# A change to a kernel

A Trainium2 kernel in raw Bass. Each change is traced through the code before it is run; then its result is given, and at the end why.

## The inputs

From the reference program:

~~~python
D_MODEL = 1024
BATCH = 1
SEQ = 256
DEPTH = 4
CHUNK = 64
QBLOCK = 128
ROPE_THETA = 10000.0
EPS = 1e-6
N_MIXERS = 3
N_A = (DEPTH + 2) // 3
N_B = (DEPTH + 1) // 3
N_C = DEPTH // 3
A_WIDTH = D_MODEL
CONV_WIDTH = 3
B_HEADS = 16
B_HEAD_DIM = 64
B_WIDTH = B_HEADS * B_HEAD_DIM
IDX_HEADS = 8
IDX_DIM = 64
IDX_ROPE_DIM = 32
TOPK_MAX = 256
B_IN_COLS = 4 * B_WIDTH + IDX_HEADS * IDX_DIM + IDX_DIM + IDX_HEADS
C_HEADS = 16
C_Q_LORA = 384
C_KV_LORA = 256
C_NOPE = 64
C_ROPE = 32
C_V = 64
C_QK = C_NOPE + C_ROPE
C_WIDTH = C_HEADS * C_V
C_IN_COLS = C_Q_LORA + C_KV_LORA + C_ROPE + C_WIDTH
DEPTH_2 = 2
N_MIXERS_2 = 2
EXPAND = 2
D_INNER = EXPAND * D_MODEL
POOL_WINDOWS = (2, 4, 8, 16)
N_POOL_GROUPS = len(POOL_WINDOWS)
POOL_GROUP_DIM = D_INNER // N_POOL_GROUPS
SB_HEADS = 16
SB_QK_DIM = 64
SB_V_DIM = D_INNER // SB_HEADS
SB_QK_WIDTH = SB_HEADS * SB_QK_DIM
Q_BLOCK = 128
RMS_EPS = 1e-6
N_POOL_LAYERS = (DEPTH_2 + 1) // 2
N_SB_LAYERS = DEPTH_2 // 2
def setup_inputs(seed=0):
    out = dict(first_inputs(seed))
    for name, value in second_inputs(seed + 1).items():
        if name != "x":
            out[name + "_2"] = value
    return out
def setup_inputs(seed=0):
    import zlib
    import numpy as np
    out = dict(_drawn_inputs(seed))
    spreads = {}
    factors = {'b_norm': 2.781,
     'b_q_norm': 8.0,
     'b_k_norm': 8.0,
     'c_norm': 8.0,
     'c_q_lat_norm': 8.0,
     'c_kv_lat_norm': 8.0,
     'c_q_norm': 8.0,
     'c_k_norm': 8.0,
     'norm_g_2': 4.042,
     'pool_scale_2': 7.192,
     'norm_f_2': 2.712}
    for name, (base, spread) in spreads.items():
        noise = np.random.default_rng([zlib.crc32(name.encode()), seed]).standard_normal(out[name].shape)
        drawn = base * np.exp(spread * noise) if base else spread * noise
        out[name] = __import__('jax').numpy.asarray(drawn.astype(out[name].dtype))
    for name, factor in factors.items():
        out[name] = (out[name] * factor).astype(out[name].dtype)
    return out
~~~

## The kernel

This version passes the check below. Parts that the changes do not touch are left out, as marked.

~~~python
from contextlib import ExitStack
import numpy as np
import concourse.bass as bass
from concourse import mybir
F32 = mybir.dt.float32
F32R = mybir.dt.float32r
I32 = mybir.dt.int32
ACT = mybir.ActivationFunctionType
ALU = mybir.AluOpType
ds = bass.ds
P = 128
D = 1024
T = 256
NK = D // P
NT = T // P
SLOT = 4096
# ... lines 17 to 21 left out
HEADS = 16
# ... lines 23 to 26 left out
A0, B0, C0, A1, P0, S0, END = 0, 10, 22, 36, 46, 62, 78
G_A, G_CW, G_CB, G_B, G_C, G_N2, G_NF = 0, 16, 64, 80, 88, 96, 112
G_QL, G_KVL, G_BQ, G_BK, G_CQ, G_CK, G_PS = 120, 123, 125, 126, 127, 128, 129
G_COLS = 145
C_ID, C_ONE, C_TRI, C_RB, C_RI, C_SEL1, C_SEL2, C_INV = 0, 128, 256, 384, 512, 640, 671, 701
C_COLS = 703
def shape_constants():
    c = np.zeros((P, C_COLS), np.float32)
# ... lines 35 to 37 left out
    for col, block, half, used in ((C_RB, 64, 32, 64), (C_RI, 64, 16, 32)):
        for b in range(0, P, block):
            for i in range(half):
                c[b + i + half, col + b + i] = -1.0
                c[b + i, col + b + i + half] = 1.0
# ... lines 43 to 56 left out
    head_sel = np.repeat(np.eye(HEADS), 64, 1).astype(np.float32)
    return c, chunk, stick, count.reshape(1, 4 * T), head_sel
class Chain:
    def __init__(self, eng, sem):
        self.eng, self.sem, self.n, self.reg, self.per = eng, sem, 0, None, 0
# ... lines 62 to 67 left out
    def enter(self, reg, first, per):
        self.reg, self.per, self.n, self.start = reg, per, self.n - first * per, self.n
    def leave(self, trips):
        self.reg, self.n = None, self.start + trips * self.per
def build(nc, a, out):
    ctx = ExitStack()
    with ctx:
        base = [16512]
        def at(name, shape, dt, offset):
            return nc.alloc_sbuf_tensor_at(name, shape, dt, offset=offset)
        def put(name, shape, dt=F32):
# ... lines 79 to 81 left out
            return at(name, shape, dt, offset)
        raw = [put(f"raw{i}", [P, SLOT]) for i in range(2)]
        whi = [put(f"whi{i}", [P, SLOT], F32R) for i in range(2)]
        wlo = [put(f"wlo{i}", [P, SLOT], F32R) for i in range(2)]
# ... lines 86 to 90 left out
        sqx = at("sqx", [P, 2 * NK, T], F32, xh_at)
        sqy = at("sqy", [P, 2 * NK, T], F32, yh_at)
        arena_at = base[0]
        arena = put("arena", [P, 48, T])
        tile_bytes = 4 * T
        y2h = at("y2h", [P, NK, T], F32R, arena_at)
        y2l = at("y2l", [P, NK, T], F32R, arena_at + 8 * tile_bytes)
        ySh = at("ySh", [P, NK, T], F32R, arena_at + 32 * tile_bytes)
        ySl = [at(f"ySl{i}", [P, 4, T], F32R, arena_at + 8 * i * tile_bytes) for i in range(2)]
# ... lines 100 to 105 stand in the diff
        vB = at("vB", [P, NT, 1024], F32, arena_at + 16 * tile_bytes)
        vC = at("vC", [P, NT, 1024], F32, arena_at + 32 * tile_bytes)
        vS = at("vS", [P, NT, 2048], F32, arena_at + 16 * tile_bytes)
        score = at("score", [P, W384], F32, arena_at + 37 * tile_bytes)
        relu = [at(f"relu{i}", [P, W384], F32, arena_at + 37 * tile_bytes + 4 * W384 * (i + 1)) for i in range(2)]
        head_sel = at("head_sel", [HEADS, 64 * HEADS], F32, arena_at + 42 * tile_bytes)
        head_selr = at("head_selr", [HEADS, 64 * HEADS], F32R, arena_at + 42 * tile_bytes)
        yrow = at("yrow", [P, NT, D], F32, arena_at + 16 * tile_bytes)
        count = at("count", [P, 4 * T], F32, arena_at + 43 * tile_bytes)
        cst = put("cst", [P, C_COLS])
        ident, ones, tri = (cst[:, c:c + P] for c in (C_ID, C_ONE, C_TRI))
        rotB, rotI = cst[:, C_RB:C_RB + P], cst[:, C_RI:C_RI + P]
# ... lines 118 to 124 left out
        wi = put("wi", [P, NT, 8])
# ... lines 126 to 129 left out
        sin_part = [at(f"sin_part{i}", [P, 2, T], F32, work_at + 8 * T * i) for i in range(2)]
        fh = at("fh", [HEADS, T], F32R, work_at + 16 * W384)
        fl = at("fl", [HEADS, T], F32R, work_at + 20 * W384)
        fac = put("fac", [P, 6, NT * HEADS])
# ... lines 134 to 138 left out
        acc = ctx.enter_context(nc.psum_tensor("acc", [P, 4, 512], F32))
        aux = ctx.enter_context(nc.psum_tensor("aux", [P, 4, 512], F32))
        sems = {}
        def sem(name):
            if name not in sems:
                sems[name] = ctx.enter_context(nc.semaphore(name))
            return sems[name]
        landed = [sem("landed0"), sem("landed1")]
        hi_ready, lo_ready = sem("hi_ready"), sem("lo_ready")
        unit_done = sem("unit_done")
        block = ctx.enter_context(nc.Block())
        def acc_tile(s, n):
            return acc[:, 2 * s + n // 2, (n % 2) * T:(n % 2) * T + T]
# ... lines 152 to 166 left out
        for first in (A0 + 8, B0 + 10, C0 + 12, A1 + 8):
            shapes[first] = shapes[first + 1] = (4, 1024)
        for first in (P0 + 12, S0 + 12):
            for u in range(first, first + 4):
# ... lines 171 to 173 left out
        def half_cut(u):
            k, c = unit_shape(u)
            return (k + 1) // 2 * c, k * c
        FILLERS = (("v", 1), ("z", 1), ("z", 2), ("v", 2), ("z", 3), ("v", 3))
        FILL = [(f, 4 * half, 4) for f in range(6) for half in range(2)]
        FILLED = (2, 4, 6, 8, 10, 12)
        def free_slot(eng, u):
            eng.wait_ge(lo_ready, 2 * u - 2)
        @block.sync
        def _(sp):
            def load(u, pieces):
                if u >= 2:
                    free_slot(sp, u)
                for dst, src in pieces:
                    sp.dma_start(dst, src).then_inc(landed[u % 2], 16)
            def slot(u, k, c):
                return raw[u % 2][:, 0:k * c].rearrange("p (k c) -> p k c", k=k)
            def rows(w, k0, k, c0, c):
                return w.rearrange("(k p) c -> p k c", p=P)[:, k0:k0 + k, c0:c0 + c]
            def plain(u, w, k0, c0):
                k, c = unit_shape(u)
                if k % 4 == 0:
                    cuts = [(i * k // 4, k // 4, 0, c) for i in range(4)]
                else:
                    cuts = [(0, k, i * c // 4, c // 4) for i in range(4)]
                load(u, [(slot(u, k, c)[:, ka:ka + kn, ca:ca + cn], rows(w, k0 + ka, kn, c0 + ca, cn))
# ... lines 200 to 205 stand in the diff
                        sp.wait_ge(lo_ready, guard)
                    for s in range(4):
# ... lines 208 to 249 stand in the diff
            u, dst = B0 + 1, slot(B0 + 1, 8, 136)
            load(u, [(dst[:, :, 0:64], rows(w, 0, 8, 4608, 64)), (dst[:, :, 64:128], rows(w, 0, 8, 4608, 64)),
                     (dst[:, 0:4, 128:136], rows(w, 0, 4, 4672, 8)), (dst[:, 4:8, 128:136], rows(w, 4, 4, 4672, 8))])
            for n in range(8):
                plain(B0 + 2 + n, w, 0, 512 * n)
# ... lines 255 to 279 left out
            for t in range(NT):
                sp.wait_ge(sem("row_ready"), t + 1)
                sp.wait_ge(sem("row_ready_v"), t + 1)
                sp.dma_start(out[0, t * P:(t + 1) * P, :], yrow[:, t, :]).then_inc(sem("stored"), 16)
            sp.wait_ge(sem("stored"), 16 * NT)
        @block.scalar
# ... lines 286 to 296 stand in the diff
                if q % 2:
                    ins.then_inc(hi_ready, 1)
# ... lines 299 to 305 stand in the diff
                if 1 in part:
                    split_half(u % 2, cut, end)
            def renorm(m, gain):
                if gain is not None:
                    for n in range(NK):
# ... lines 311 to 322 stand in the diff
                        .then_inc(sem("sq_ready"), 1)
            def root(m):
                act.wait_ge(sem("ms_ready"), m + 1)
                A(rT[:, 2:4], rT[:, 0:2], ACT.Sqrt).then_inc(sem("sd_ready"), 1)
            def y_high(count, dst, src):
                act.wait_ge(sem("y_ready"), count)
                A(dst, src, ACT.Copy).then_inc(sem("yh_ready"), 1)
            y_count = [0]
            def conv_layer(u0, m):
                cgS, zr, sz, yA = (arena[:, n, :] for n in (10, 12, 14, 17))
# ... lines 333 to 343 stand in the diff
                ky = 0 if m == 0 else 8
                for b in range(2):
                    step(b, 0, b, u0 + b)
                with act.Fori(1, 4) as i:
                    for b in range(2):
                        step(b, i, i * 2 + b, i * 2 + (u0 + b))
                y_count[0] += 8
                split(u0 + 10)
            renorm(0, G_A)
            split(1)
            root(0)
            conv_layer(A0, 0)
            def sines(tables, done):
                act.wait_ge(sem("angle_ready"), done)
                for n in tables:
                    A(table[:, n, :], work[:, n, 0:T], ACT.Sin).then_inc(sem("table_ready"), 1)
            sines((2, 3), 2)
            renorm(1, G_B)
# ... lines 362 to 366 left out
            def take_heads(u, rows, squares, t, gain):
                act.wait_ge(unit_done, u + 1)
                src = acc[rows, 2 * (u % 2):2 * (u % 2) + 2, :].rearrange("p b (n t) -> p (b n) t", n=2)
                A(squares, src, ACT.Square)
                A(arena[rows, t:t + 4, :], src, ACT.Copy, scale=G[rows, gain:gain + 1]).then_inc(sem("qk_raw"), 1)
            def head_root(n, dst):
                act.wait_ge(sem("hms_ready"), n)
                A(dst, mean, ACT.Sqrt).then_inc(sem("hsd_ready"), 1)
            def factor_high(n, src):
                act.wait_ge(sem("f_psum"), n)
                A(fh[:, :], src, ACT.Copy).then_inc(sem("fh_ready"), 1)
            ALL, K4, Q4, K64 = slice(0, P), slice(64, 96), slice(0, 96), slice(0, 64)
            take_heads(B0 + 2, ALL, sqy[:, 0:4, :], 0, G_BQ)
            split(B0 + 4)
            for h in range(8):
# ... lines 382 to 384 left out
                A(relu[h % 2][:, :], aux[:, h % 2, 0:W384], ACT.Relu).then_inc(sem("idx_relu"), 1)
                if h == 1:
                    take_heads(B0 + 3, ALL, sqy[:, 4:8, :], 4, G_BQ)
            split(B0 + 5)
            take_heads(B0 + 4, ALL, sqy[:, 8:12, :], 8, G_BK)
            split(B0 + 6)
            take_heads(B0 + 5, ALL, sqy[:, 12:16, :], 12, G_BK)
            head_root(1, fq)
            split(B0 + 7)
            act.wait_ge(sem("sel_in"), 16)
            A(head_selr[:, :], head_sel[:, :], ACT.Copy).then_inc(sem("sel_ready"), 1)
            A(ident16[:, :], ident[0:HEADS, 0:HEADS], ACT.Copy).then_inc(sem("sel_ready"), 1)
            def values(v, u, n, s):
                act.wait_ge(unit_done, u + 1)
                for t in range(NT):
                    A(v[:, t, 512 * n:512 * n + 512], acc[:, 2 * s + t, :], ACT.Copy,
# ... lines 401 to 407 left out
            def silu(t, n, count):
                act.wait_ge(sem("z_raw"), count)
                A(arena[:, t:t + n, :], arena[:, t:t + n, :], ACT.Silu).then_inc(sem("z_ready"), 1)
# ... lines 411 to 413 left out
            def softmax_heads(layer, last_out):
# ... lines 415 to 417 left out
                for i in range(HEADS + 2):
                    if i < HEADS:
                        L, st = logit_buf(i)
                        act.wait_ge(sem("logits"), h0 + i + 1)
                        A(L[:, 0:P], L[:, 0:P], ACT.Exp, bias=st[:, 0:1], scale=nfq[:, i:i + 1], accum_out=st[:, 2:3])\
                            .then_inc(sem("exp_ready"), 1)
                        A(L[:, P:W384], L[:, P:W384], ACT.Exp, bias=st[:, 1:2], scale=nfq[:, HEADS + i:HEADS + i + 1],
                          accum_out=st[:, 3:4]).then_inc(sem("exp_ready"), 1)
                    if 2 <= i <= HEADS + 1:
# ... lines 427 to 430 left out
                        A(work[:, 2 + h % 2, :], aux[:, 2 + h % 2, 0:W384], ACT.Copy)\
# ... lines 432 to 438 left out
            def latents(u, n0, count):
# ... lines 440 to 445 left out
                A(arena[:, 8 + n0:8 + n0 + count, :], src[:, 0:count, :], ACT.Square).then_inc(sem("lat_sq"), 1)
# ... lines 447 to 452 left out
            A(arena[K4, 13, :], arena[K4, 38, :], ACT.Square).then_inc(sem("lat_sq"), 1)
            act.wait_ge(sem("lms_ready"), 1)
            A(cf[:, LFAC:LFAC + 4], cf[:, LMEAN:LMEAN + 4], ACT.Sqrt).then_inc(sem("lsd_ready"), 1)
# ... lines 456 to 460 left out
            for n in range(4):
# ... lines 462 to 469 left out
                A(sqx[K64, 4 * n:4 * n + 4, :], src, ACT.Square).then_inc(sem("k_sq"), 1)
                split(C0 + 6 + n)
            act.wait_ge(sem("ssq_heads"), 3)
            for n in range(4):
                take_heads(C0 + 8 + n, Q4, sqx[Q4, 4 * n:4 * n + 4, :], 4 * n, G_CQ)
# ... lines 475 to 483 left out
            renorm(3, G_A + 8)
# ... lines 485 to 487 left out
            renorm(4, G_N2)
            split(P0 + 1)
            root(4)
            for i, (kind, g) in enumerate(POOL_UNITS):
                if kind == "x":
                    split(P0 + i + 2)
                elif kind == "z":
                    split(P0 + i + 2)
                    act.wait_ge(sem("z_raw"), 4 + g + 1)
                    A(arena[:, 39:43, :], arena[:, 39:43, :], ACT.Silu).then_inc(sem("z_ready"), 1)
                else:
                    y_count[0] += 1
                    dst = (yh if g < 2 else y2h)[:, 4 * (g % 2):4 * (g % 2) + 4, :]
                    y_high(y_count[0], dst, arena[:, 39:43, :])
                    split(P0 + i + 2)
                if (kind, g) in (("z", 0), ("mix", 0), ("mix", 1), ("mix", 2)):
                    n = g + (kind == "mix")
                    act.wait_ge(sem("pooled"), n + 1)
                    A(ph[:, :, :], pad[2][:, :, 16:16 + T], ACT.Copy).then_inc(sem("ph_ready"), 1)
# ... lines 507 to 509 left out
            renorm(5, G_N2 + 8)
# ... lines 511 to 520 left out
            for i in range(HEADS + 1):
# ... lines 522 to 525 left out
                if i < HEADS:
                    z, l = work[:, i % 2, :], work[:, 2 + i % 2, :]
                    act.wait_ge(sem("zs_ready"), i + 1)
                    me.link(A(l, z, ACT.Abs))
                    me.link(A(l, l, ACT.Exp, scale=-1.0))
                    A(l, l, ACT.Ln, bias=1.0).then_inc(sem("ln_ready"), 1)
                if i < 14:
                    split_quarter(S0 + 7 + i // 2, i % 2 * 2)
                if 1 <= i <= HEADS:
# ... lines 535 to 538 left out
                    A(work[:, 4 + h % 2, :], work[:, h % 2, :], ACT.Exp).then_inc(sem("a_ready"), 1)
# ... lines 540 to 550 left out
            for t in range(NT):
                act.wait_ge(sem("out_psum"), 2 * t + 1)
                A(yrow[:, t, 0:512], acc[:, 2 * t, :], ACT.Copy, scale=rT[:, 4 + t:5 + t])\
                    .then_inc(sem("row_ready"), 1)
        @block.vector
        def _(dve):
# ... lines 557 to 565 stand in the diff
                c = half_cut(u)[1] // 4
                c = slice(c * q, c * q + c)
                ins = TT(wlo[u % 2][:, c], raw[u % 2][:, c], whi[u % 2][:, c].bitcast(F32), ALU.subtract)
                if q % 2:
                    ins.then_inc(lo_ready, 1)
            def split(u, part=(0, 1)):
                cut, end = half_cut(u)
                if 0 in part:
                    dve.wait_ge(hi_ready, 2 * u + 1)
                    split_half(u % 2, 0, cut)
                if 1 in part:
# ... lines 577 to 586 stand in the diff
                            dve.wait_ge(unit_done, (A0, B0, C0, A1, P0, S0, END)[m])
                        dst = xT[:, 2 * c:2 * c + 2, :]
                        src = aux[:, c, :].rearrange("p (n t) -> p n t", n=2)
                        if m == 0:
                            V.tensor_copy(dst, src).then_inc(sem("x_ready"), 1)
                        else:
                            TT(dst, src, dst, ALU.add).then_inc(sem("x_ready"), 1)
                    if c and gain is not None:
                        dve.wait_ge(sem("x_ready"), 4 * m + c)
                        for n in (2 * c - 2, 2 * c - 1):
                            dve.wait_ge(sem("xh_ready"), 8 * m + n + 1)
                            STT(xl[:, n, :], xT[:, n, :], G[:, gain + n:gain + n + 1], xh[:, n, :].bitcast(F32),
                                ALU.mult, ALU.subtract).then_inc(sem("xl_ready"), 1)
                    if c and m == 6:
                        dve.wait_ge(sem("x_ready"), 4 * m + c)
# ... lines 602 to 609 stand in the diff
                me.link(TT(arena[:, 0:2, :], arena[:, 0:2, :], arena[:, 2:4, :], ALU.add))
                TT(arena[:, 0, :], arena[:, 0, :], arena[:, 1, :], ALU.add).then_inc(sem("sq_sum"), 1)
            def newton(x, ms, t):
                me.link(TT(t, x, x, ALU.mult))
                me.link(STT(t, t, -0.5, ms, ALU.mult, ALU.mult))
# ... lines 615 to 631 left out
            def take(u, t, name, scale=None, s=None):
                dve.wait_ge(unit_done, u + 1)
                for c in range(2):
                    src, dst = two(acc[:, 2 * (u % 2 if s is None else s) + c, :]), arena[:, t + 2 * c:t + 2 * c + 2, :]
                    if scale is None:
                        ins = TT(dst, src, rb, ALU.mult)
                    else:
                        ins = STT(dst, src, scale, rb, ALU.mult, ALU.mult)
                ins.then_inc(sem(name), 1)
            dve.wait_ge(sem("ga_psum"), 1)
            me.link(V.tensor_copy(G[:, 0:16], acc[:, 3, 0:16]))
            renorm(0, G_A)
# ... lines 644 to 649 left out
            def conv_layer(u0, j2, k):
                cgS, u0t, zr, bgr, sz, c1, g, yA = (arena[:, n, :] for n in (10, 11, 12, 13, 14, 15, 16, 17))
                w0 = G_CW + 24 * j2
                def col(n, j):
                    return G[:, ds(j + n, 1)]
                def step(b, j, u):
                    dve.wait_ge(unit_done, u + 1)
                    TT(zr, acc_tile(b, 3), r[:, :], ALU.mult).then_inc(sem("zr_ready"), 1)
                    dve.wait_ge(sem("cg_ready"), j + (8 * k + 1))
# ... lines 659 to 671 stand in the diff
                    step(b, b, u0 + b)
                with dve.Fori(1, 4) as i:
                    me.enter(i, 1, 6)
                    for b in range(2):
                        step(b, i * 2 + b, i * 2 + (u0 + b))
                me.leave(3)
            conv_layer(A0, 0, 0)
            split(A0 + 10)
            renorm(1, G_B)
# ... lines 681 to 691 left out
            V.tensor_copy(wi[:, :, :], aux[:, 1, T:T + 16].rearrange("p (t h) -> p t h", t=NT)).then_inc(sem("wi_ready"), 1)
            side, rot = [0], [0]
            def rope_sin(rows, sin, n):
# ... lines 695 to 697 left out
                src = two(aux[:, 2 + side[0] % 2, :])[rows, 0:n, :]
                by = sin[rows].rearrange("p (n t) -> p n t", n=1).broadcast_to([rows.stop - rows.start, n, T])
                TT(sin_part[rot[0] % 2][rows, 0:n, :], src, by, ALU.mult).then_inc(sem("side_used"), 1)
                side[0] += 1
                rot[0] += 1
            def spread_norm(rows, t, n_rope):
                dve.wait_ge(sem("side_psum"), side[0] + 1)
                dve.wait_ge(sem("rope_done"), n_rope)
                TT(arena[rows, t:t + 2, :], two(aux[:, 2 + side[0] % 2, :])[rows], arena[rows, t:t + 2, :], ALU.mult)\
                    .then_inc(sem("side_used"), 1)
                side[0] += 1
            def head_factor(n, dst, sums, coef, addend, post, const):
                dve.wait_ge(sem("ssq_heads"), n)
                for t in range(NT):
                    c = slice(HEADS * t, HEADS * t + HEADS)
                    ins = TS(mean[:, c], sums[:, c], coef[:, t:t + 1],
                             addend if isinstance(addend, float) else addend[:, t:t + 1], ALU.mult, ALU.add)
# ... lines 715 to 717 left out
                me.link(V.reciprocal(dst, dst))
                if post is None:
                    newton(dst, mean, scrap).then_inc(sem("hr_ready"), 1)
                    return
                me.link(newton(dst, mean, scrap))
                for t in range(NT):
                    c = slice(HEADS * t, HEADS * t + HEADS)
                    ins = TS(dst[:, c], dst[:, c], post[:, t:t + 1], const, ALU.mult, ALU.mult)
                if dst is fq:
# ... lines 727 to 729 left out
            def factor_low(n, src):
                dve.wait_ge(sem("fh_ready"), n)
                TT(fl[:, :], src, fh[:, :].bitcast(F32), ALU.subtract).then_inc(sem("fl_ready"), 1)
            ALL = slice(0, P)
# ... lines 734 to 738 left out
            for h in range(8):
                dve.wait_ge(sem("idx_relu"), h + 1)
                for t, (lo, hi) in enumerate(((0, P), (P, W384))):
                    w, src = wi[:, t, h:h + 1], relu[h % 2]
                    if h == 0:
                        dve.wait_ge(sem("wi_ready"), 1)
                        ins = TS(score[:, lo:hi], src[:, lo:hi], w, None, ALU.mult)
                    else:
                        ins = STT(score[:, lo:hi], src[:, lo:hi], w, score[:, lo:hi], ALU.mult, ALU.add)
# ... lines 748 to 758 left out
            def top64(lo, hi):
# ... lines 760 to 764 left out
                TS(pick[:, lo:hi], s, (HIDDEN + TAKEN) / 2, NEG, ALU.is_gt, ALU.mult).then_inc(sem("picked"), 1)
# ... lines 766 to 787 left out
            def gate(t, z0, bank, n):
# ... lines 789 to 791 left out
                TT(ytmp[:, :], acc[:, bank, 0:T], arena[:, z0 + t, :], ALU.mult).then_inc(sem("y_ready"), 1)
# ... lines 793 to 825 left out
            def latents_low(u, n0, count, done):
                dve.wait_ge(sem("lath_ready"), n0 + count)
                dve.wait_ge(sem("lat_sq"), done)
                for n in range(n0, n0 + count):
                    gain = G_QL + n if n < 3 else G_KVL + n - 3
                    STT(yl[:, n, :], acc_tile(u % 2, n - n0), G[:, gain:gain + 1], yh[:, n, :].bitcast(F32),
                        ALU.mult, ALU.subtract).then_inc(sem("latl_ready"), 1)
# ... lines 833 to 904 left out
            def pool_y_low(g):
                dve.wait_ge(sem("yh_ready"), 32 + g + 1)
                rows = slice(4 * (g % 2), 4 * (g % 2) + 4)
                hi, lo = (yh, yl) if g < 2 else (y2h, y2l)
# ... lines 909 to 941 left out
            renorm(5, G_N2 + 8)
# ... lines 943 to 955 left out
            for i in range(HEADS + 3):
# ... lines 957 to 972 left out
                if 1 <= i <= HEADS:
                    h = i - 1
                    dve.wait_ge(sem("c_psum"), h + 1)
                    TT(work[:, h % 2, :], work[:, h % 2, :], aux[:, 2 + h % 2, 0:W384], ALU.subtract)\
                        .then_inc(sem("expo_ready"), 1)
                if i >= 3:
# ... lines 979 to 982 left out
                    TT(ytmp[:, :], acc[:, h % 2, 0:T], arena[:, 32 + h, :], ALU.mult).then_inc(sem("y_ready"), 1)
# ... lines 984 to 991 left out
            for t in range(NT):
                dve.wait_ge(sem("out_psum"), 2 * t + 2)
                TS(yrow[:, t, 512:1024], acc[:, 2 * t + 1, :], rT[:, 4 + t:5 + t], None, ALU.mult)\
                    .then_inc(sem("row_ready_v"), 1)
        @block.gpsimd
        def _(pool):
            TT, TS = nc.gpsimd.tensor_tensor, nc.gpsimd.tensor_scalar
            me = Chain(pool, sem("pool_chain"))
            nc.gpsimd.memset(grow[:, :, :], 1.0).then_inc(sem("grow_clear"), 1)
# ... lines 1001 to 1007 stand in the diff
                pool.wait_ge(sem("yh_ready"), yl_n[0])
                TT(dst, src, high.bitcast(F32), ALU.subtract).then_inc(sem("yl_ready"), 1)
            def conv_layer(k):
                cgS, u0t, zr, bgr, sz, c1, g, yA = (arena[:, n, :] for n in (10, 11, 12, 13, 14, 15, 16, 17))
                if k == 1:
# ... lines 1013 to 1017 left out
                with pool.Fori(0, 8) as j:
# ... lines 1019 to 1024 left out
                    TT(yl[:, ds(j, 1), :], yA, yh[:, ds(j, 1), :].bitcast(F32), ALU.subtract)\
# ... lines 1026 to 1028 left out
            pool.wait_ge(sem("cst_in"), 16)
            me.link(nc.gpsimd.tensor_copy(arena[:, 24, :], table[:, 3, :].bitcast(I32)))
            def angles(n):
                ang = arena[:, 25, :]
                me.link(TS(ang, arena[:, 24, :], cst[:, C_INV + n:C_INV + n + 1], None, ALU.mult))
                for s, quarter in ((0, 0.25), (1, 0.0)):
# ... lines 1035 to 1037 left out
                    me.link(TS(k_, k_, MAGIC, None, ALU.subtract))
# ... lines 1039 to 1044 left out
                        me.link(TS(w_, w_, float(np.pi / 2), None, ALU.add))
                    TS(w_, w_, -PI_SAFE, PI_SAFE, ALU.max, ALU.min).then_inc(sem("angle_ready"), 1)
            def token_squares(m):
                pool.wait_ge(sem("sq_ready"), 2 * m + 2)
                me.link(TT(arena[:, 0:4, :], arena[:, 0:4, :], arena[:, 4:8, :], ALU.add))
                me.link(TT(arena[:, 0:2, :], arena[:, 0:2, :], arena[:, 2:4, :], ALU.add))
# ... lines 1051 to 1056 stand in the diff
            def rope(tiles, cos, rows, use):
                n = rope_n[0]
                by = cos[rows].rearrange("p (n t) -> p n t", n=1).broadcast_to(list(tiles.shape))
                pool.wait_ge(sem("side_psum"), use + 1)
                me.link(TT(tiles, tiles, by, ALU.mult))
                pool.wait_ge(sem("side_used"), use + 1)
                TT(tiles, tiles, sin_part[n % 2][rows, 0:tiles.shape[1], :], ALU.add).then_inc(sem("rope_done"), 1)
                rope_n[0] += 1
            ALL, K4, Q4 = slice(0, P), slice(64, 96), slice(0, 96)
# ... lines 1066 to 1071 left out
            def y_parts(hi, lo):
                pool.wait_ge(sem("y_ready"), yl_n[0] + 1)
                nc.gpsimd.tensor_copy(hi, ytmp[:, :]).then_inc(sem("yh_ready"), 1)
                y_low(lo, ytmp[:, :], hi)
# ... lines 1076 to 1093 left out
            mid = slice(16, 16 + T)
            pool.wait_ge(sem("pad_clear"), 1)
            for g in range(4):
                pool.wait_ge(sem("xb_taken"), 2 * g + 2)
                src = 0
                for n in range(ORDER[g] + 1):
                    w, lo = 2 ** n, 2 ** (n + 1) - 1
                    dst = 1 + n % 2
                    me.link(TT(pad[dst][:, :, lo:16 + T], pad[src][:, :, lo:16 + T],
                               pad[src][:, :, lo - w:16 + T - w], ALU.add))
                    src = dst
# ... lines 1105 to 1107 left out
                TT(pad[2][:, :, mid], pad[src][:, :, mid], pad[0][:, :, mid], ALU.subtract).then_inc(sem("pooled"), 1)
                pool.wait_ge(sem("ph_ready"), g + 1)
                TT(pl[:, :, :], pad[2][:, :, mid], ph[:, :, :].bitcast(F32), ALU.subtract).then_inc(sem("pl_ready"), 1)
# ... lines 1111 to 1114 left out
            for h in range(HEADS):
                hi, lo = (yh[:, h], yl[:, h]) if h < 8 else (ySh[:, h - 8], ySl[h // 4 - 2][:, h % 4])
                y_parts(hi, lo)
            pool.wait_ge(sem("stick_in"), 16)
        @block.tensor
        def _(pe):
# ... lines 1121 to 1126 left out
            def w_view(u, k, c):
                return (whi[u % 2][:, 0:k * c].rearrange("p (k c) -> p k c", k=k),
                        wlo[u % 2][:, 0:k * c].rearrange("p (k c) -> p k c", k=k))
            def unit(u, tiles, h, l, before=None, k0=0, first=True, part=None):
                K, C = unit_shape(u)
# ... lines 1132 to 1140 stand in the diff
                    for n, (o, c, m) in enumerate(tiles):
                        ins = three(o, wh[:, k, c:c + m], wl[:, k, c:c + m], h[:, k0 + k, :], l[:, k0 + k, :],
                                    first and k == 0 and n % 2 == 0)
                if ka + kn == K:
                    ins.then_inc(unit_done, 1)
            def in_tiles(s):
                return [(acc_tile(s, n), P * n, P) for n in range(4)]
            def x_wait(m):
                def before(k):
                    pe.wait_ge(sem("xl_ready"), 8 * m + k + 1)
                    if k == 6 and m == 0:
                        transpose_parameters()
                        pe.wait_ge(sem("cst_in"), 16)
                return before
            def square_sums(m):
                if m < 6:
                    pe.wait_ge(sem("sq_sum"), m + 1)
                for n in range(1 if m < 6 else NK):
                    if m == 6 and n % 4 == 0:
                        pe.wait_ge(sem("sq_ready"), 2 * m + 1 + n // 4)
                    for t in range(NT):
# ... lines 1162 to 1169 left out
            def spread(m):
                pe.wait_ge(sem("rt_ready"), m + 1)
                for t in range(NT):
                    ins = mm(aux[:, 1, t * P:t * P + P], rT[:, 4 + t:5 + t].broadcast_to([P, P]), ident, True)
                ins.then_inc(sem("r_psum"), 1)
            def out_unit(u, k0, h, l, wait, first):
                unit(u, [(aux_tile(n), P * n, P) for n in range(NK)], h, l, wait, k0=k0, first=first)
            def last_out_unit(u, k0, h, l, before):
                wh, wl = w_view(u, 4, 1024)
                pe.wait_ge(lo_ready, 2 * u + 2)
                before()
                for n in range(NK):
                    c = slice(P * n, P * n + P)
                    for k in range(4):
                        ins = three(aux_tile(n), wh[:, k, c], wl[:, k, c], h[:, k0 + k, :], l[:, k0 + k, :], False)
                    if n % 2 and n < NK - 1:
# ... lines 1186 to 1198 stand in the diff
                nc.tensor.transpose(aux[:, 2, 0:P], grow[:, 0, :], ident)
                nc.tensor.transpose(aux[:, 2, P:P + 18], grow[0:18, 1, :], ident[0:18, 0:18]).then_inc(sem("g_psum"), 1)
            def out_pair(u, y0):
                out_unit(u, 0, yh, yl, lambda kt: pe.wait_ge(sem("yl_ready"), y0 + kt + 1), True)
                last_out_unit(u + 1, 4, yh, yl, lambda: pe.wait_ge(sem("yl_ready"), y0 + 8))
            def conv_layer(u0, m, k, y0):
                unit(u0, in_tiles(0), xh, xl, x_wait(m))
                square_sums(m)
                unit(u0 + 1, in_tiles(1), xh, xl, spread_late(m))
                whv, wlv = zip(*(w_view(b, 8, 512) for b in range(2)))
                with pe.Fori(1, 4) as i:
                    for b in range(2):
                        pe.wait_ge(sem("acc_free"), i * 2 + (8 * k + b - 1))
                        for kt in range(8):
                            if kt in (0, 4):
                                pe.wait_ge(lo_ready, i * 4 + (2 * (u0 + b) + 1 + kt // 4))
# ... lines 1215 to 1219 left out
                out_pair(u0 + 8, y0)
            conv_layer(A0, 0, 0, 0)
# ... lines 1222 to 1225 left out
            for k in range(8):
                if k in (0, 4):
                    pe.wait_ge(lo_ready, 2 * u + 1 + k // 4)
# ... lines 1229 to 1239 left out
            def rotate(tiles, rot, rows, out_rows):
                o = side_bank()
                mm(o[0:out_rows, 0:T * tiles.shape[1]], rot[rows, 0:out_rows], tiles, True)\
                    .then_inc(sem("side_psum"), 1)
            def token_sums(dst, squares, rows, by, first):
                n_by = by.shape[1]
                return [(dst[:, HEADS * t + n_by * i:HEADS * t + n_by * i + n_by],
                         squares[rows, i, t * P:t * P + P], by, first and t == 0 and i == 0)
                        for t in range(NT) for i in range(squares.shape[1])]
# ... lines 1249 to 1252 left out
            def between(products, signal, first, each):
                def before(k):
                    for p in products[max(0, k - first) * each:max(0, k - first + 1) * each]:
                        ins = mm(*p)
                        if p is products[-1] and signal:
                            ins.then_inc(sem(signal), 1)
                return before
            def factors_by_head(n, src, o):
                pe.wait_ge(sem("hr_ready"), n)
                for t in range(NT):
                    ins = nc.tensor.transpose(o[:, t * P:t * P + P], src[:, HEADS * t:HEADS * t + HEADS], ident)
# ... lines 1264 to 1270 left out
            ALL, K4, Q4, K64 = slice(0, P), slice(64, 96), slice(0, 96), slice(0, 64)
            pair_ones = cst[:, C_SEL2 + 14:C_SEL2 + 16]
# ... lines 1273 to 1277 left out
            for t in range(NT):
                ins = nc.tensor.transpose(aux[:, 1, T + 8 * t:T + 8 * t + 8], ytmp[0:8, t * P:t * P + P],
                                          ident[0:8, 0:8])
# ... lines 1281 to 1286 left out
            for h in range(8):
# ... lines 1288 to 1290 left out
                t, rows = 32 + h // 2, slice(64 * (h % 2), 64 * (h % 2) + 64)
                o = aux[:, h % 2, :]
                mm(o[:, 0:P], arena[rows, t, 0:P], arena[rows, 36, 0:P], True)
                mm(o[:, P:W384], arena[rows, t, P:T], arena[rows, 36, :], True).then_inc(sem("idx_s"), 1)
# ... lines 1295 to 1306 left out
            def v_unit(u, s, k0=0, kn=8):
                wh, wl = w_view(u, 8, 512)
                for k in range(k0, k0 + kn):
                    if k in (0, 4):
                        pe.wait_ge(lo_ready, 2 * u + 1 + k // 4)
# ... lines 1312 to 1333 left out
            def softmax_heads(layer, q, k, v):
                h0 = HEADS * layer
                for i in range(HEADS + 3):
# ... lines 1337 to 1351 left out
                    if i >= 3:
                        h = i - 3
                        t, rows = h // 2, slice(64 * (h % 2), 64 * (h % 2) + 64)
# ... lines 1355 to 1392 left out
            def ukv(n):
                u = C0 + 4 + n
                wh, wl = w_view(u, 2, 512)
                for k in range(2):
                    pe.wait_ge(lo_ready, 2 * u + 1 + k)
# ... lines 1398 to 1480 left out
            for i in range(HEADS + 2):
# ... lines 1482 to 1487 left out
                if 1 <= i <= HEADS:
# ... lines 1489 to 1492 left out
                    o, sp = aux[:, 2 + h % 2, :], work[:, 2 + h % 2, :]
                    mm(o[:, 0:T], tri, sp[:, 0:T], True)
                    mm(o[:, P:T], ones, sp[:, T:W384], False)
                    mm(o[:, T:W384], tri, sp[:, T:W384], False).then_inc(sem("c_psum"), 1)
# ... lines 1497 to 1516 left out
            for h in range(3):
                hi, lo = (yh[:, 4 * h:4 * h + 4], yl[:, 4 * h:4 * h + 4]) if h < 2 else (ySh[:, 0:4], ySl[0])
# ... lines 1519 to 1551 left out
~~~

## The check

Each version is built for the chip and then run in the instruction-level simulator with its race detector on. The run must end, and the outputs must be finite and agree with the reference within bounds. A version can fail by a data race, a semaphore race, a deadlock, NaN or inf, wrong values, a read of memory that it has not written, or a refusal by the build. The simulator fills memory that was never written with NaN and refuses most reads of bytes that still belong to an earlier tile.

## Change 1, to the kernel above

~~~diff
--- before.py
+++ after.py
@@ -100,6 +100,7 @@
         pad = [at(f"pad{i}", [P, 4, T + 16], F32, arena_at + (16 + 5 * i) * tile_bytes) for i in range(3)]
         ph = at("ph", [P, 4, T], F32R, arena_at + 31 * tile_bytes)
         pl = at("pl", [P, 4, T], F32R, arena_at + 35 * tile_bytes)
+        raw_third = at("raw_third", [P, SLOT], F32, arena_at + 32 * tile_bytes)
         upad = at("upad", [P, T + 2], F32, arena_at + 18 * tile_bytes)
         xrow = at("xrow", [P, NT, D], F32, arena_at)
         grow = at("grow", [P, 2, P], F32, arena_at + 22 * tile_bytes)
@@ -200,6 +201,14 @@
                          for ka, kn, ca, cn in cuts])
             def conv_layer(u0, j):
                 src = a["a_w_in"][j].rearrange("(k p) (s c) -> s p k c", p=P, s=4)
+                quad = a["a_w_in"][j].rearrange("(k p) (s c) -> p k s c", p=P, s=4)
+                def first_tile(k):
+                    return sp.dma_start(raw[0][:, 512 * k:512 * k + 512].rearrange("p (s c) -> p s c", s=4),
+                                        quad[:, k, :, 0:P])
+                def whole(dst, f, signal):
+                    to = dst[:, :].rearrange("p (k c) -> p k c", k=8)
+                    for s in range(4):
+                        sp.dma_start(to[:, :, s * P:s * P + P], src[s][:, :, f * P:f * P + P]).then_inc(signal, 16)
                 def step(b, f, guard):
                     dst = slot(b, 8, 512)
                     if guard is not None:
@@ -208,42 +217,25 @@
                         sp.dma_start(dst[:, :, s * P:s * P + P], src[s][:, :, ds(f * P, P)])\
                             .then_inc(landed[b], 16)
                 if u0 == 0:
-                    dst = slot(0, 8, 512)
-                    for k, signal in ((0, sem("first_half")), (4, landed[0])):
-                        for s in range(4):
-                            sp.dma_start(dst[:, k:k + 4, s * P:s * P + P], src[s][:, k:k + 4, 0:P]).then_inc(signal, 16)
-                    small_inputs(False)
-                    step(1, 1, None)
+                    for k in range(8):
+                        first_tile(k).then_inc(sem(f"first_in{k // 2}"), 16)
+                    sp.dma_start(cst[:, P:C_COLS], a["constants"][:, P:C_COLS]).then_inc(sem("cst_in"), 16)
+                    whole(raw[1], 1, landed[1])
+                    whole(raw_third, 2, landed[0])
+                    step(1, 3, 4)
                 else:
                     for b in range(2):
                         step(b, b, 2 * (u0 + b) - 2)
-                with sp.Fori(1, 4) as i:
+                with sp.Fori(2 if u0 == 0 else 1, 4) as i:
                     for b in range(2):
                         step(b, i * 2 + b, i * 4 + 2 * (u0 + b) - 2)
                 for h in range(2):
                     plain(u0 + 8 + h, a["a_w_out"][j], 4 * h, 0)
-            def small_inputs(first):
-                rows = ((G_A, "a_norm", 16), (G_CW, "a_conv_w", 48), (G_CB, "a_conv_b", 16), (G_B, "b_norm", 8),
-                        (G_C, "c_norm", 8), (G_N2, "norm_g_2", 16), (G_NF, "norm_f_2", 8),
-                        (G_QL, "c_q_lat_norm", 3), (G_KVL, "c_kv_lat_norm", 2))
-                for col, name, c in rows[:1] if first else rows[1:]:
-                    sp.dma_start(grow[col:col + c, 0, :], a[name].rearrange("(n c) -> n c", c=P))\
-                        .then_inc(sem("a_norm_in" if first else "grow_in"), 16)
-                if first:
-                    return
-                others = [(grow[g:g + 1, 0, 64 * half:64 * half + 64], a[name])
-                          for half in range(2) for g, name in ((G_BQ, "b_q_norm"), (G_BK, "b_k_norm"))]
-                others += [(grow[G_CQ:G_CQ + 1, 0, 0:96], a["c_q_norm"]), (grow[0:1, 1, 0:96], a["c_k_norm"]),
-                           (grow[17:18, 1, 0:64], a["c_k_norm"][:, 0:64]),
-                           (grow[1:17, 1, :], a["pool_scale_2"].rearrange("(n c) -> n c", c=P))]
-                for dst, src in others:
-                    sp.dma_start(dst, src).then_inc(sem("grow_in"), 16)
             sp.dma_start(ident, a["constants"][:, C_ID:C_ID + P]).then_inc(sem("ident_in"), 16)
-            for t in range(NT):
-                sp.dma_start(xrow[:, t, :], a["x"][0, t * P:(t + 1) * P, :]).then_inc(sem("x_in"), 16)
-            sp.dma_start(cst[:, P:C_COLS], a["constants"][:, P:C_COLS]).then_inc(sem("cst_in"), 16)
-            sp.wait_ge(sem("grow_clear"), 1)
-            small_inputs(True)
+            for half in range(2):
+                c = slice(512 * half, 512 * half + 512)
+                for t in range(NT):
+                    sp.dma_start(xrow[:, t, c], a["x"][0, t * P:(t + 1) * P, c]).then_inc(sem(f"x_in{half}"), 16)
             conv_layer(A0, 0)
             w = a["b_w_in"][0]
             plain(B0, w, 0, 4096)
@@ -286,11 +278,30 @@
         def _(act):
             me = Chain(act, sem("act_chain"))
             A = nc.scalar.activation
-            def split_half(b, lo, hi):
-                A(whi[b][:, lo:hi], raw[b][:, lo:hi], ACT.Copy).then_inc(hi_ready, 1)
+            def small_inputs(first):
+                rows = ((G_A, "a_norm", 16), (G_CW, "a_conv_w", 48), (G_CB, "a_conv_b", 16), (G_B, "b_norm", 8),
+                        (G_C, "c_norm", 8), (G_N2, "norm_g_2", 16), (G_NF, "norm_f_2", 8),
+                        (G_QL, "c_q_lat_norm", 3), (G_KVL, "c_kv_lat_norm", 2))
+                for col, name, c in rows[:1] if first else rows[1:]:
+                    act.dma_start(grow[col:col + c, 0, :], a[name].rearrange("(n c) -> n c", c=P))\
+                        .then_inc(sem("a_norm_in" if first else "grow_in"), 16)
+                if first:
+                    return
+                others = [(grow[g:g + 1, 0, 64 * half:64 * half + 64], a[name])
+                          for half in range(2) for g, name in ((G_BQ, "b_q_norm"), (G_BK, "b_k_norm"))]
+                others += [(grow[G_CQ:G_CQ + 1, 0, 0:96], a["c_q_norm"]), (grow[0:1, 1, 0:96], a["c_k_norm"]),
+                           (grow[17:18, 1, 0:64], a["c_k_norm"][:, 0:64]),
+                           (grow[1:17, 1, :], a["pool_scale_2"].rearrange("(n c) -> n c", c=P))]
+                for dst, src in others:
+                    act.dma_start(dst, src).then_inc(sem("grow_in"), 16)
+            act.wait_ge(sem("grow_clear"), 1)
+            small_inputs(True)
+            small_inputs(False)
+            def split_half(b, lo, hi, third=False):
+                A(whi[b][:, lo:hi], (raw_third if third else raw[b])[:, lo:hi], ACT.Copy).then_inc(hi_ready, 1)
             def split_quarter(u, q):
                 if q == 0:
-                    act.wait_ge(landed[u % 2], 64 * (u // 2 + 1))
+                    act.wait_ge(landed[u % 2], 64 * (u // 2 + u % 2))
                     act.wait_ge(unit_done, u - 1)
                 c = half_cut(u)[1] // 4
                 ins = A(whi[u % 2][:, c * q:c * q + c], raw[u % 2][:, c * q:c * q + c], ACT.Copy)
@@ -299,7 +310,7 @@
             def split(u, part=(0, 1)):
                 cut, end = half_cut(u)
                 if 0 in part:
-                    act.wait_ge(landed[u % 2], 64 * (u // 2 + 1))
+                    act.wait_ge(landed[u % 2], 64 * (u // 2 + u % 2))
                     if u >= 2:
                         act.wait_ge(unit_done, u - 1)
                     split_half(u % 2, 0, cut)
@@ -311,12 +322,11 @@
                         act.wait_ge(sem("x_ready"), 4 * m + n // 2 + 1)
                         A(xh[:, n, :], xT[:, n, :], ACT.Copy, scale=G[:, gain + n:gain + n + 1])\
                             .then_inc(sem("xh_ready"), 1)
-                        if m == 0 and n == 3:
-                            act.wait_ge(sem("first_half"), 64)
-                            split_half(0, 0, half_cut(0)[0])
-                if m == 0:
-                    act.wait_ge(landed[0], 64)
-                    split_half(0, *half_cut(0))
+                        if m == 0 and n % 2:
+                            q = n // 2
+                            act.wait_ge(sem(f"first_in{q}"), 32)
+                            A(whi[0][:, 1024 * q:1024 * q + 1024], raw[0][:, 1024 * q:1024 * q + 1024], ACT.Copy)\
+                                .then_inc(sem("first_hi") if q % 2 == 0 else hi_ready, 1)
                 for n in range(2):
                     act.wait_ge(sem("x_ready"), 4 * m + 2 * n + 2)
                     A(arena[:, 4 * n:4 * n + 4, :], xT[:, 4 * n:4 * n + 4, :], ACT.Square)\
@@ -333,11 +343,12 @@
                 def step(b, i, j, u):
                     act.wait_ge(unit_done, u + 1)
                     A(cgS, acc_tile(b, 1), ACT.Copy).then_inc(sem("cg_ready"), 1)
-                    act.wait_ge(landed[b], i * 64 + 64 * (u0 // 2 + 2))
-                    split_half(b, 0, SLOT // 2)
+                    act.wait_ge(landed[b], i * 64 + 64 * (u0 // 2 + 1 + b))
+                    third = isinstance(u, int) and u == A0
+                    split_half(b, 0, SLOT // 2, third)
                     act.wait_ge(sem("zr_ready"), ky + j + 1)
                     A(sz, zr, ACT.Silu).then_inc(sem("sz_ready"), 1)
-                    split_half(b, SLOT // 2, SLOT)
+                    split_half(b, SLOT // 2, SLOT, third)
                     act.wait_ge(sem("y_ready"), y0 + j + 1)
                     A(yh[:, ds(j, 1), :], yA, ACT.Copy).then_inc(sem("yh_ready"), 1)
                 y0 = y_count[0]
@@ -557,9 +568,17 @@
             me = Chain(dve, sem("dve_chain"))
             V = nc.vector
             TT, TS, STT = V.tensor_tensor, V.tensor_scalar, V.scalar_tensor_tensor
-            def split_half(b, lo, hi):
-                TT(wlo[b][:, lo:hi], raw[b][:, lo:hi], whi[b][:, lo:hi].bitcast(F32), ALU.subtract)\
-                    .then_inc(lo_ready, 1)
+            def split_half(b, lo, hi, third=False):
+                TT(wlo[b][:, lo:hi], (raw_third if third else raw[b])[:, lo:hi], whi[b][:, lo:hi].bitcast(F32),
+                   ALU.subtract).then_inc(lo_ready, 1)
+            def first_quarter(q):
+                c = slice(1024 * q, 1024 * q + 1024)
+                if q % 2 == 0:
+                    dve.wait_ge(sem("first_hi"), q // 2 + 1)
+                else:
+                    dve.wait_ge(hi_ready, q // 2 + 1)
+                TT(wlo[0][:, c], raw[0][:, c], whi[0][:, c].bitcast(F32), ALU.subtract)\
+                    .then_inc(sem("first_lo") if q % 2 == 0 else lo_ready, 1)
             def split_quarter(u, q):
                 if q % 2 == 0:
                     dve.wait_ge(hi_ready, 2 * u + 1 + q // 2)
@@ -577,10 +596,10 @@
                     dve.wait_ge(hi_ready, 2 * u + 2)
                     split_half(u % 2, cut, end)
             def renorm(m, gain):
-                if m == 0:
-                    dve.wait_ge(sem("x_psum"), 1)
                 for c in range(5):
                     if c < 4:
+                        if m == 0:
+                            dve.wait_ge(sem("x_psum"), c + 1)
                         if m and c < 3:
                             dve.wait_ge(sem("out_bank"), 3 * (m - 1) + c + 1)
                         elif m:
@@ -602,8 +621,8 @@
                         for n in (2 * c - 2, 2 * c - 1):
                             TS(arena[:, 40 + n, :], xT[:, n, :], G[:, G_NF + n:G_NF + n + 1], None, ALU.mult)\
                                 .then_inc(sem("xg_ready"), 1)
-                    if m == 0 and c in (2, 4):
-                        split(0, (c // 4,))
+                    if m == 0 and c:
+                        first_quarter(c - 1)
             def token_squares(m):
                 dve.wait_ge(sem("sq_ready"), 2 * m + 2)
                 me.link(TT(arena[:, 0:4, :], arena[:, 0:4, :], arena[:, 4:8, :], ALU.add))
@@ -659,13 +678,14 @@
                     TT(u0t, cgS, acc_tile(b, 2), ALU.mult).then_inc(sem("u0_ready"), 1)
                     TT(bgr, acc_tile(b, 0), r[:, :], ALU.mult).then_inc(sem("acc_free"), 1)
                     dve.wait_ge(hi_ready, u * 2 + 5)
-                    split_half(b, 0, SLOT // 2)
+                    third = isinstance(u, int) and u == A0
+                    split_half(b, 0, SLOT // 2, third)
                     dve.wait_ge(sem("u_ready"), j + (8 * k + 1))
                     me.link(TS(c1, upad[:, 2:T + 2], col(w0 + 16, j), col(G_CB + 8 * j2, j), ALU.mult, ALU.add))
                     me.link(STT(c1, upad[:, 1:T + 1], col(w0 + 8, j), c1, ALU.mult, ALU.add))
                     me.link(STT(c1, upad[:, 0:T], col(w0, j), c1, ALU.mult, ALU.add))
                     dve.wait_ge(hi_ready, u * 2 + 6)
-                    split_half(b, SLOT // 2, SLOT)
+                    split_half(b, SLOT // 2, SLOT, third)
                     dve.wait_ge(sem("gate_ready"), j + (8 * k + 1))
                     TT(yA, c1, g, ALU.mult).then_inc(sem("y_ready"), 1)
                 for b in range(2):
@@ -1001,7 +1021,6 @@
             pool.dma_start(table[:, 3, :].bitcast(I32), a["positions"].broadcast_to([P, T]))\
                 .then_inc(sem("pos_in"), 16)
             pool.dma_start(mask[:, :], a["chunk_mask"]).then_inc(sem("mask_in"), 16)
-            pool.dma_start(head_sel[:, :], a["head_sel"]).then_inc(sem("sel_in"), 16)
             yl_n = [0]
             def y_low(dst, src, high):
                 yl_n[0] += 1
@@ -1051,6 +1070,7 @@
                 TT(arena[:, 0, :], arena[:, 0, :], arena[:, 1, :], ALU.add).then_inc(sem("sq_sum"), 1)
             angles(1)
             conv_layer(0)
+            pool.dma_start(head_sel[:, :], a["head_sel"]).then_inc(sem("sel_in"), 16)
             token_squares(1)
             angles(0)
             rope_n = [0]
@@ -1132,9 +1152,13 @@
                 wh, wl = w_view(u, K, C)
                 ka, kn = part or (0, K)
                 for k in range(ka, ka + kn):
-                    if k == 0:
+                    if u == 0 and k % 4 == 0:
+                        pe.wait_ge(sem("first_lo"), k // 4 + 1)
+                    if u == 0 and k % 4 == 2:
+                        pe.wait_ge(lo_ready, k // 4 + 1)
+                    if u and k == 0:
                         pe.wait_ge(lo_ready, 2 * u + 1)
-                    if k == (K + 1) // 2:
+                    if u and k == (K + 1) // 2:
                         pe.wait_ge(lo_ready, 2 * u + 2)
                     if before:
                         before(k)
@@ -1186,13 +1210,17 @@
                         ins.then_inc(sem("out_bank"), 1)
                 ins.then_inc(unit_done, 1)
             pe.wait_ge(sem("ident_in"), 16)
-            pe.wait_ge(sem("x_in"), 32)
             for n in range(NK):
+                if n % 4 == 0:
+                    pe.wait_ge(sem(f"x_in{n // 4}"), 32)
                 for t in range(NT):
                     ins = nc.tensor.transpose(aux_tile(n)[:, t * P:t * P + P], xrow[:, t, n * P:n * P + P], ident)
-            ins.then_inc(sem("x_psum"), 1)
-            pe.wait_ge(sem("a_norm_in"), 16)
-            nc.tensor.transpose(acc[:, 3, 0:16], grow[0:16, 0, :], ident[0:16, 0:16]).then_inc(sem("ga_psum"), 1)
+                if n % 2:
+                    ins.then_inc(sem("x_psum"), 1)
+                if n == 1:
+                    pe.wait_ge(sem("a_norm_in"), 16)
+                    nc.tensor.transpose(acc[:, 3, 0:16], grow[0:16, 0, :], ident[0:16, 0:16])\
+                        .then_inc(sem("ga_psum"), 1)
             def transpose_parameters():
                 pe.wait_ge(sem("grow_in"), 16 * 16)
                 pe.wait_ge(sem("x_ready"), 3)
~~~

### Trace

1. The hunks, in order.
 - `raw_third`, a [P, 4096] F32 view at `arena_at + 32 * tile_bytes`.
 - SP `conv_layer`: `first_tile` and `whole`; semaphores `first_in0..3`, `landed`, `cst_in`; for `u0 == 0` the loop starts at 2.
 - SP prologue: `small_inputs` leaves and x loads by column halves on `x_in0`/`x_in1`.
 - ACT: `small_inputs` arrives, `split_half` gains `third`, `landed` thresholds change, unit 0 splits by quarters on `first_hi`/`hi_ready`.
 - DVE: `first_quarter`, `first_lo`, per-bank `x_psum`, `third`.
 - Pool: the `head_sel` DMA moves after `conv_layer(0)`.
 - PE: `unit` waits for u == 0, the transpose prologue, `ga_psum` moved.

2. Bytes of `raw_third`. `tile_bytes` is 1024 and SLOT * 4 is 16384, so it covers arena tiles 32..47, ending exactly at the 48-tile arena. Printed early users are xrow (tiles 0..7), conv tiles 10..17, upad (18 and 8 bytes of 19), grow (22) and angles at 24, 25. None meets it. `head_sel` (42..45) does, and that is the DMA moved. The tile of `k_` in `angles` is left out, so nothing is claimed about it.

3. Is the moved `head_sel` write ordered after both reads of `raw_third`? ACT reads it in the b = 0 static step, before `A(yh[:, ds(j, 1), :], yA, ACT.Copy)` with `yh_ready`. DVE reads its second half before `TT(yA, c1, g, ALU.mult).then_inc(sem("y_ready"), 1)`, and ACT waits `y_ready` before that copy. Pool's `yl` subtract consumes `yh` on all eight trips before the DMA; its exact wait is left out. ScalarE and VectorE queues are strict FIFO by the Trainium skill (PSUM page, engine versus sequencer instructions), so these counts cover the earlier reads. ACT still waits `sel_in` 16 before its copy. The consumer chain closes.

4. `landed` counts, layer 0. Unit 1 gives `landed[1]` 64 by `whole(raw[1], 1, landed[1])`; unit 2 gives `landed[0]` 64. `split(1)` waits 64 * (0 + 1) = 64. Static step b = 0 waits 64 * (0 + 1 + 0) = 64 for unit 2; b = 1 waits 128 for unit 3, which SP loads by `step(1, 3, 4)`. Loop i = 1: b = 0 waits 128 (unit 4), b = 1 waits 192 (unit 5). i = 3: 256 for unit 8 and 320 for unit 9. By formula, unit 8 is 64 * 4 and unit 9 is 64 * 5. Equal.

5. A middle and a late unit. Units 2, 4, ..., 36 are 18 loads on `landed[0]`, so unit 36 needs 1152 = 64 * (36 // 2). The A1 steps wait 64 * 19 for unit 38 and 64 * 20 for unit 39; the general formula gives the same. Could two loads in flight satisfy one wait early, the hazard the Trainium skill describes under why a DMA increments by 16? Unit 3 is issued only after lo_ready 4, that is after unit 1's wait was passed. Unit 4 is issued after lo_ready 6, after unit 2's wait. The thresholds are met by one set of increments only.

6. SP loop. For layer 0, Fori(2, 4) gives i = 2: f = 4, guard 6; f = 5, guard 8; i = 3: f = 6, guard 10; f = 7, guard 12. These equal 2u - 2 for units 4..7. Unit 4 overwrites raw[0], last read for unit 0, and guard 6 means unit 2's splits are done, later on DVE. Unit 3 overwrites raw[1] after lo_ready 4, unit 1 finished. No SP wait depends on a later SP load.

7. Does `third` pick the right buffer? `isinstance(u, int) and u == A0` holds only for u = 0, the static b = 0 step of layer 0, whose split prepares unit 2. u = 1 reads raw[1] with unit 3. Loop u is a register expression and A1 has u = 36, 37. DVE and ACT use the same condition. Correct.

8. Quarters of unit 0. `first_tile(k)` fills columns 512k..512k+511 as s, c, matching slot(0, 8, 512). `first_in{k // 2}` gets two DMAs, 32, and ACT waits 32. Quarter q covers k = 2q, 2q + 1. ACT increments first_hi (q = 0), hi_ready 1 (q = 1), first_hi 2, hi_ready 2. DVE waits the same and gives first_lo 1, lo_ready 1, first_lo 2, lo_ready 2. PE waits at k = 0: first_lo 1; k = 2: lo_ready 1; k = 4: first_lo 2; k = 6: lo_ready 2. Unit 1 then finds hi_ready 3, 4 and lo_ready 3, 4 as before.

9. Could the interleave deadlock? DVE at c = 1 first copies bank 1 (x_ready 2), then needs xh_ready 2 and first_hi 1; ACT reaches both at n = 0, 1 with x_ready 1. At c = 4 it needs xh_ready 8 and hi_ready 2; ACT's n = 7 needs x_ready 4, given at c = 3. PE does all transposes before unit 0, blocked only by `x_in` and `a_norm_in`. ACT issues `a_norm_in` after Pool's `grow_clear`. No cycle.

10. Early `x_psum`. Odd n completes tiles 2c and 2c + 1, which DVE reads as `aux[:, c, :]` while PE goes on. The definition of `aux_tile` is left out; DVE's unchanged `(n t)` reading of bank c fixes the correspondence. PE writes a later bank, so no shared bank × quadrant; the G transpose lands in acc bank 3, and PE's next acc writes are banks 0 and 1.

11. Can ACT's squares overwrite arena 0..7 while PE still reads xrow there? The squares wait only x_ready 2 for n = 0. But ACT already passed `act.wait_ge(sem("x_ready"), 4 * m + n // 2 + 1)` at n = 6, which is 4, implying x_psum 4 and all transposes complete. Closed by that wait.

12. Parameters on ACT. Rows after the first number 8; `others` are 4 + 2 + 1 + 1 = 8; 16 DMAs match `16 * 16`. The highest partition is G_CQ = 127. Plain DMAs from ACT are legal HWDGE by the Trainium skill (DMA page). grow is memset before `grow_clear`, which ACT waits on. `G` for ACT's scale is ordered by x_ready, after DVE's linked copy.

13. Constants: `cst_in` still gets one 16, waited by Pool and by PE at k = 6. x halves: each `x_in` gets two DMAs, waited at 32 before n = 0 and n = 4. New views and slices have matching shapes: [P, 4, 128] for `first_tile`, [P, 8, 128] for `whole`.

14. No fault follows. The riskiest new access is the `raw_third` load into arena tiles 32..47, with `head_sel` arriving there; it is closed by `yh_ready` before Pool leaves `conv_layer(0)`. Next is the shifted `landed` numbering, which agrees for units 1..9 and 36..39. What remains is an unseen arena user, such as `k_`, or an unseen `landed` wait. The forecast is a pass.

Verdict before the run: it passes the check (chance of passing: 86 in 100).

### Result

The version passed the check. It also gave the right result on a Trainium2 chip.

## Why change 1 passed

A near version failed with a data race:

~~~text
RaceCondition: Single-core race (core 0)
WRITE(raw_third_73) without proper synchronization with prior op WRITE(head_sel_83) that updates sel_in to 16, but this WRITE only waited on sel_in >= 0. Both are SDMA packets (numbered per (queue, engine) ring, over the whole run, in the order their producers registered them): prior is packets on SWDGE queue 0 (qPoolDynamic) engines 0,1,2,3,4,5,6,7,8,9,10,11,12,13,14,15 (#2 on engine 0); current is packets on HWDGE queue of SP (qSPDynamicHW) engines 0,1,2,3,4,5,6,7,8,9,10,11,12,13,14,15 (#18 on engine 0): different DMA queues, and nothing but a waited semaphore orders packets across queues. R [cut]
[cut]
~~~

From that version to this one:

~~~diff
--- before.py
+++ after.py
@@ -1022,5 +1022,4 @@
                 .then_inc(sem("pos_in"), 16)
             pool.dma_start(mask[:, :], a["chunk_mask"]).then_inc(sem("mask_in"), 16)
-            pool.dma_start(head_sel[:, :], a["head_sel"]).then_inc(sem("sel_in"), 16)
             yl_n = [0]
             def y_low(dst, src, high):
@@ -1072,4 +1071,5 @@
             angles(1)
             conv_layer(0)
+            pool.dma_start(head_sel[:, :], a["head_sel"]).then_inc(sem("sel_in"), 16)
             token_squares(1)
             angles(0)
~~~

The easiest place to break is the overlay of `raw_third` on `head_sel`. `raw_third` is 16384 bytes at `arena_at + 32 * tile_bytes`, arena tiles 32 to 47. `head_sel` is 4096 bytes at tile 42, tiles 42 to 45. Both are written by DMA, one from SP, one from Pool.

The near version issues `pool.dma_start(head_sel[:, :], a["head_sel"])` right after the `mask` load. The message names that pair: `raw_third` written with only `sel_in >= 0` behind it, after a `head_sel` write on another queue. Nothing orders them. The rule is in the message, "nothing but a waited semaphore orders packets across queues", and the Trainium skill's DMA page agrees.

This version issues the load after `conv_layer(0)`. Before it, ACT waits `landed[0]` at 64 for unit 2 and both engines read `raw_third`. DVE's second read precedes `y_ready`, ACT's copy waits `y_ready` and raises `yh_ready`, and Pool's subtract uses `yh`. Pool's exact wait is in left-out lines. So the write of `raw_third` and its reads come before the `head_sel` load, and `sel_in` at 16 still guards its consumer.

The trace in hindsight. The forecast was right. Step 3 decided it, with the overlap counted in step 2. Step 9 is false in "blocked only by `x_in` and `a_norm_in`": PE also waits `pe.wait_ge(sem("ident_in"), 16)`, which SP's first DMA raises, so the absence of a cycle stands. The other numbers recount correctly. Step 3 rested on Pool's left-out wait, step 10 on the left-out `aux_tile`; step 2 left the tile of `k_` open. The pass settles for the checker that no unseen early arena user collides with tiles 32 to 47 and that no left-out `landed` wait disagrees; the chip run gave the right result.

To carry over. When a new DMA buffer is laid over arena bytes that another queue's early DMA also fills, check that the second load is issued only after a semaphore chain that covers the first load's landing and all reads of it.
